# A change to a kernel

A Trainium2 kernel in Tile for eight cores. Each change is traced through the code before it is run; then its result is given, and at the end why.

## The inputs

From the reference program:

~~~python
D_MODEL = 1024
BATCH = 1
SEQ = 1024
DEPTH = 1
CHUNK = 64
EPS = 1e-6
CONV_CH = D_MODEL
CONV_WIDTH = 31
SGU_CH = D_MODEL
SGU_GROUPS = 8
SGU_GROUP_CH = SGU_CH // SGU_GROUPS
SGU_BLOCK = 128
IN_WIDTH = 2 * CONV_CH + 2 * SGU_CH + 2 * D_MODEL
PEER_HEADS = 8
PEER_N_KEYS = 128
PEER_N_EXPERTS = PEER_N_KEYS * PEER_N_KEYS
PEER_TOPK = 16
PEER_D_KEY = 256
PEER_D_HALF = PEER_D_KEY // 2
PEER_TOKEN_BLOCK = 128
kernel_name = "hybrid_conv_sgu_peer_adaln_block"
_drawn_inputs = setup_float32
def setup_float32(seed: int = 0) -> dict:
    key = jax.random.key(0)
    ks = jax.random.split(key, 24)
    f32 = jnp.float32
    L, D = DEPTH, D_MODEL
    def nrm(k, shape, scale):
        return jax.random.normal(k, shape, f32) * scale
    return {
        "x": nrm(ks[0], (BATCH, SEQ, D), 1.0),
        "c": nrm(ks[1], (BATCH, D), 1.0),
        "w_ada": nrm(ks[2], (L, D, 6 * D), 0.5 * D ** -0.5),
        "b_ada": nrm(ks[3], (L, 6 * D), 0.01),
        "g_norm1": 1.0 + nrm(ks[4], (L, D), 0.02),
        "w_in": nrm(ks[5], (L, D, IN_WIDTH), D ** -0.5),
        "conv_dw_w": nrm(ks[6], (L, CONV_WIDTH, CONV_CH), CONV_WIDTH ** -0.5),
        "conv_dw_b": nrm(ks[7], (L, CONV_CH), 0.01),
        "conv_ln_g": 1.0 + nrm(ks[8], (L, CONV_CH), 0.02),
        "conv_ln_b": nrm(ks[9], (L, CONV_CH), 0.01),
        "w_conv_out": nrm(ks[10], (L, CONV_CH, D), CONV_CH ** -0.5),
        "sgu_ln_g": 1.0 + nrm(ks[11], (L, SGU_CH), 0.02),
        "sgu_ln_b": nrm(ks[12], (L, SGU_CH), 0.01),
        "w_spatial": nrm(ks[13], (L, SGU_GROUPS, SGU_BLOCK, SGU_BLOCK), SGU_BLOCK ** -0.5),
        "b_spatial": 1.0 + nrm(ks[14], (L, SGU_GROUPS, SGU_BLOCK), 0.02),
        "w_sgu_out": nrm(ks[15], (L, SGU_CH, D), SGU_CH ** -0.5),
        "w_out": nrm(ks[16], (L, D, D), D ** -0.5),
        "g_norm2": 1.0 + nrm(ks[17], (L, D), 0.02),
        "w_query": nrm(ks[18], (L, D, PEER_HEADS * PEER_D_KEY), D ** -0.5),
        "sub_keys": nrm(ks[19], (L, PEER_HEADS, 2, PEER_N_KEYS, PEER_D_HALF), PEER_D_HALF ** -0.5),
        "expert_u": nrm(ks[20], (L, PEER_N_EXPERTS, D), D ** -0.5),
        "expert_v": nrm(ks[21], (L, PEER_N_EXPERTS, D), 1.0),
        "g_final": 1.0 + nrm(ks[22], (D,), 0.02),
    }
def setup_float32(seed=0):
    import zlib
    import numpy as np
    out = dict(_drawn_inputs(seed))
    spreads = {}
    factors = {'g_norm1': 3.98,
     'conv_dw_b': 64.0,
     'conv_ln_g': 200.0,
     'conv_ln_b': 200.0,
     'sgu_ln_g': 99.017,
     'sgu_ln_b': 200.0,
     'b_spatial': 85.835,
     'g_final': 22.046,
     'g_norm2': 46.895}
    for name, (base, spread) in spreads.items():
        noise = np.random.default_rng([zlib.crc32(name.encode()), seed]).standard_normal(out[name].shape)
        drawn = base * np.exp(spread * noise) if base else spread * noise
        out[name] = jnp.asarray(drawn.astype(out[name].dtype))
    for name, factor in factors.items():
        out[name] = (out[name] * factor).astype(out[name].dtype)
    return out
def setup_inputs():
    return {k: jnp.asarray(v).astype(jnp.bfloat16) for k, v in setup_float32(0).items()}
~~~

## The kernel

This version passes the check below. Parts that the changes do not touch are left out, as marked.

~~~python
from concourse import mybir
import concourse.bass as bass
from concourse.masks import make_identity
from concourse.kernels.custom_comms.mesh import tile_mesh_einops_device
BF = mybir.dt.bfloat16
F32 = mybir.dt.float32
U32 = mybir.dt.uint32
ALU = mybir.AluOpType
ACT = mybir.ActivationFunctionType
AX = mybir.AxisListType
EIGHT = ("core_a", "core_b", "hbm")
GROUPS = [list(range(8))]
EPS = 1e-6
DVE_TAPS = 15
ND = 96
NS = 32
STEPS = 32
PT = 48
GT = 7
GS = 10
SPANS = ((0, 48, 64), (48, 32, 0), (80, 16, 64), (96, 32, 32))
def input_shard_spec():
    return {
        "conv_dw_w": (None, None, EIGHT),
        "conv_dw_b": (None, EIGHT),
    }
def kernel(tc, ins, outs):
    nc = tc.nc
    V, S, T = nc.vector, nc.scalar, nc.tensor
    pid = nc.sync.partition_id()
    def a2a(out, in_, pattern):
        tile_mesh_einops_device(tc, out, in_, rearrange=pattern, replica_groups=GROUPS)
    def gather(out, in_, pattern):
        tile_mesh_einops_device(tc, out, in_, repeat=pattern, replica_groups=GROUPS)
    with tc.sbuf_pool(name="sb", bufs=1) as pool, tc.psum_pool(name="ps", bufs=1) as pp, \
            tc.manual_schedule(engines={mybir.EngineType.PE, mybir.EngineType.SP, mybir.EngineType.DVE, mybir.EngineType.Activation, mybir.EngineType.Pool}):
        def t2(shape, dtype=BF, name="t2"):
            return pool.tile(shape, dtype, name=name, tag="t2k", bufs=8)
        def t4(shape, dtype=F32, name="t4"):
            return pool.tile(shape, dtype, name=name, tag="t4k", bufs=4)
        def mm(shape, dtype=F32, name="mm"):
            return pp.tile(shape, dtype, name=name, tag="mm", bufs=6)
        def sm(shape, dtype=F32, name="sm"):
            return pp.tile(shape, dtype, name=name, tag="sm", bufs=2)
        def keep(shape, dtype, name):
            return pool.tile(shape, dtype, name=name)
# ... lines 47 to 59 left out
        def rsqrt(out, in_, scale=1.0):
            n, f = out.shape
            V.tensor_scalar(out=out, in0=in_, scalar1=scale, scalar2=EPS, op0=ALU.mult, op1=ALU.add)
            nc.gpsimd.tensor_tensor(out=out, in0=out, in1=mhalf[0:n, 0:f], op=ALU.pow)
        epsb = keep([128, 1], F32, "epsb")
        nc.gpsimd.memset(epsb[:], EPS)
        def rsqrt_act(out, in_):
            S.activation(out=out, in_=in_, func=ACT.Sqrt, bias=epsb[0:out.shape[0], :])
            V.reciprocal(out, out)
# ... lines 69 to 72 left out
        DEP = mybir.DependencyInfo(mybir.DependencyClass.Sync, mybir.DependencyReason.DATA)
        def load(out, in_, after=None):
            d = nc.sync.dma_start(out=out, in_=in_)
            if after is not None:
                tc.add_manual_dep(d.ins, after.ins.name, DEP, reason="keep the exchange's path free")
            if len(issued) >= 4:
                tc.add_manual_dep(d.ins, issued[-4].ins.name, DEP, reason="pace the loads")
            issued.append(d)
        def rows(eng, tile_, dst, ap, n):
            eng.dma_start(out=tile_[dst:dst + n, :], in_=ap.rearrange("o (r c) -> (o r) c", c=128))
        rows(nc.sync, cr, 0, ins["c"][:, :], 8)
        rows(S, br, 0, ins["g_norm1"][:, :], 8)
        xt = pool.tile([128, 8, 1024], BF, name="xt", tag="s16a")
        wada = pool.tile([128, 8, 768], BF, name="wada", tag="wada")
        wav = ins["w_ada"][0].rearrange("(k p) c -> p k c", p=128)
        win = pool.tile([128, 6, 8, 128], BF, name="win", tag="gr0")
        wiv = ins["w_in"][0].rearrange("(k p) (s g c) -> p s k g c", p=128, s=6, g=8)
        def load_x(i, eng_load):
            eng_load(xt[:, i, :], ins["x"][0, i * 128:(i + 1) * 128, :])
        def load_win(s_, eng_load):
            eng_load(win[:, s_], wiv[:, s_, :, bass.ds(pid, 1), :].rearrange("p k o c -> p k (o c)"))
        def plain(o, i):
            nc.sync.dma_start(out=o, in_=i)
# ... lines 96 to 106 left out
        UT = pool.tile([128, 8, 2048], BF, name="UT", tag="s32u")
        sgu = pool.tile([128, 8, 1024], BF, name="sgu", tag="s32q")
# ... lines 109 to 116 left out
        S.activation(out=th[:], in_=cv[:], func=ACT.Tanh, scale=0.5)
        cs = keep([128, 8], F32, "cs")
        V.scalar_tensor_tensor(out=cs[:], in0=th[:], scalar=1.0, in1=cv[:], op0=ALU.add, op1=ALU.mult)
        c2 = keep([128, 8, 2], BF, "c2")
        V.tensor_scalar(out=c2[:, :, 0], in0=cs[:], scalar1=0.5, scalar2=None, op0=ALU.mult)
        V.scalar_tensor_tensor(out=c2[:, :, 1], in0=cs[:], scalar=0.5, in1=c2[:, :, 0], op0=ALU.mult, op1=ALU.subtract)
        ssq = keep([128, 8], F32, "ssq")
        rr = keep([128, 8], F32, "rr")
        def stats(i, act):
            junk = UT[:, i, 0:1024]
            if act:
                S.activation(out=junk, in_=xt[:, i, :], func=ACT.Square, accum_out=ssq[:, i:i + 1])
            else:
                V.scalar_tensor_tensor(out=junk, in0=xt[:, i, :], scalar=1.0, in1=xt[:, i, :],
                                       op0=ALU.mult, op1=ALU.mult, accum_out=ssq[:, i:i + 1])
        def diag(qt):
            cl = slice(2 * qt, 2 * qt + 2)
            nc.gpsimd.tensor_scalar(out=rr[:, cl], in0=ssq[:, cl], scalar1=1.0 / 1024, scalar2=EPS, op0=ALU.mult, op1=ALU.add)
            nc.gpsimd.tensor_tensor(out=rr[:, cl], in0=rr[:, cl], in1=mhalf[:, 0:2], op=ALU.pow)
            for i in (2 * qt, 2 * qt + 1):
                nc.gpsimd.tensor_scalar(out=dr[:, i, :], in0=ident[:], scalar1=rr[:, i:i + 1], scalar2=None, op0=ALU.mult)
        nT = pool.tile([128, 8, 1024], BF, name="nT", tag="s16b")
        def xhat_mm(qt):
            res = []
            for h in range(4):
                ps = mm([128, 2, 256], name="xps")
                for k in (0, 1):
                    for i in range(2):
                        T.matmul(ps[:, k, i * 128:(i + 1) * 128], lhsT=xt[:, 2 * qt + i, (2 * h + k) * 128:(2 * h + k + 1) * 128],
                                 rhs=dr[:, 2 * qt + i, :], start=True, stop=True)
                res.append(ps)
            return res
        def xhat_out(qt, pss):
            for k in (0, 2, 1, 3, 4, 6, 5, 7):
                dst = nT[:, k, qt * 256:(qt + 1) * 256]
                ps = pss[k // 2][:, k % 2, :]
                if k // 2 % 2 == 0:
                    S.activation(out=dst, in_=ps, func=ACT.Identity, scale=sc1[:, k:k + 1], bias=modT[:, k:k + 1])
                else:
                    V.tensor_scalar(out=dst, in0=ps, scalar1=sc1[:, k:k + 1], scalar2=modT[:, k:k + 1],
                                    op0=ALU.mult, op1=ALU.add)
        modT = keep([128, 48], F32, "modT")
        modb = keep([128, 6], F32, "modb")
        def modulation(j0, nj):
            mps = sm([128, nj, 2], name="mps")
            for j in range(nj):
                for k in range(8):
                    T.matmul(mps[:, j, :], lhsT=wada[:, k, (j0 + j) * 128:(j0 + j + 1) * 128], rhs=c2[:, k, :],
                             start=(k == 0), stop=(k == 7))
            return mps
        def modulation_out(mps, j0, nj):
            ml = keep([128, nj], F32, "modl%d" % j0)
            V.tensor_reduce(out=ml[:], in_=mps[:], axis=AX.X, op=ALU.add)
            V.tensor_tensor(out=modb[:, j0:j0 + nj], in0=ml[:], in1=vc[:, 8 + j0:8 + j0 + nj], op=ALU.add)
        def modulation_send(j0, nj):
            gather(modT[:, 8 * j0:8 * (j0 + nj)].rearrange("p (r j) -> p r j", r=8), modb[:, j0:j0 + nj], "R p j -> S p R j")
        stats(0, True)
        stats(1, False)
        diag(0)
        bps0 = sm([128, 14], BF, name="bps0")
# ... lines 177 to 189 left out
        load_x(7, load)
        stats(2, True)
        stats(3, False)
        diag(1)
        load(wada[:, :, 256:768], wav[:, :, bass.ds(pid * 512 + 2048, 512)])
# ... lines 195 to 207 left out
        uring = pool.tile([128, 6, 1024], BF, name="uring", tag="wada")
        uraw = []
        euv = ins["expert_u"].rearrange("o (r i p) d -> (o r) i p d", r=8, p=128)
        def load_u(n):
            for i in range(len(uraw), min(len(uraw) + n, done_u[0] + 6, 16)):
                u_ = uring[:, i % 6, :]
                load(u_, euv[bass.ds(pid, 1), i].rearrange("o p d -> (o p) d"))
                uraw.append(u_)
        done_u = [0]
        def u_transposes(n, pick=lambda i: True, hold=False, get=None, between=()):
            between = list(between)
            held = []
            for i in range(done_u[0], min(done_u[0] + n, 16)):
                load_u(i + 1 - len(uraw) if i >= len(uraw) else 0)
                ps = (get or sm)([128, 8, 128], BF, name="ups")
                for k in range(8):
                    if between:
                        between.pop(0)()
                    T.transpose(ps[:, k, :], uraw[i][:, k * 128:(k + 1) * 128], ident[:])
                held.append((i, ps, pick(i)))
                if not hold:
                    u_out(held)
                    held = []
                done_u[0] += 1
            return held
        def u_out(held):
            for i, ps, act in held:
                if act:
                    S.activation(out=UT[:, :, i * 128:(i + 1) * 128], in_=ps[:], func=ACT.Copy)
                else:
                    V.tensor_copy(UT[:, :, i * 128:(i + 1) * 128], ps[:])
        wcs = pool.tile([128, 2, 8, 1024], BF, name="wcs", tag="s32w")
# ... lines 240 to 242 left out
        V.scalar_tensor_tensor(out=sc1[:], in0=modT[:, 8:16], scalar=1.0, in1=vc[:, 0:8], op0=ALU.add, op1=ALU.mult)
        g1h = keep([128, 8], F32, "g1h")
        sc2 = keep([128, 8], F32, "sc2")
        zp = t4([128, 30 + 1024], BF, name="zp")
        V.memset(zp[:, 0:30], 0.0)
        def pT(s_, hf):
            ps = mm([128, 512], name="pps")
            for k in range(8):
                T.matmul(ps[:], lhsT=win[:, s_, k, :], rhs=nT[:, k, hf * 512:(hf + 1) * 512], start=(k == 0), stop=(k == 7))
            return ps
        def pq(s_, qt):
            ps = mm([128, 256], name="pq")
            for k in range(8):
                T.matmul(ps[:], lhsT=win[:, s_, k, :], rhs=nT[:, k, qt * 256:(qt + 1) * 256], start=(k == 0), stop=(k == 7))
            return ps
        def zgate(qt):
            pg = pq(1, qt)
            return pg
        def ztanh(pg):
            tg = t2([128, 256], F32, name="tg")
            S.activation(out=tg[:], in_=pg[:], func=ACT.Tanh, scale=0.5)
            return tg
        def zval(qt, tg):
            pv = pq(0, qt)
            V.scalar_tensor_tensor(out=zp[:, 30 + qt * 256:30 + (qt + 1) * 256], in0=tg[:], scalar=1.0, in1=pv[:],
                                   op0=ALU.add, op1=ALU.mult)
        acc = t4([128, 1024], F32, name="acc")
        first = 31 - DVE_TAPS
        def dve_taps(pairs):
            for hf, k in pairs:
                ah = acc[:, hf * 512:(hf + 1) * 512]
                src = zp[:, k + hf * 512:k + hf * 512 + 512]
                if k == first:
                    V.tensor_scalar(out=ah, in0=src, scalar1=dwh[:, k:k + 1], scalar2=dwb, op0=ALU.mult, op1=ALU.add)
                else:
                    V.scalar_tensor_tensor(out=ah, in0=src, scalar=dwh[:, k:k + 1], in1=ah, op0=ALU.mult, op1=ALU.add)
        xhat_out(0, early)
        def warm_up(n):
            spin = mm([128, 128], name="spin")
            for i in range(n):
                T.matmul(spin[:], lhsT=zero[:], rhs=ident[:], start=True, stop=True)
        warm_up(14)
        pg0 = zgate(0)
        early = xhat_mm(1)
        stats(4, True)
        tg0 = ztanh(pg0)
        stats(5, False)
        diag(2)
        xhat_out(1, early)
        zval(0, tg0)
        pg1 = zgate(1)
        stats(6, True)
        stats(7, False)
        diag(3)
        early = xhat_mm(2)
# ... lines 298 to 304 left out
        V.tensor_scalar(out=dwh[:], in0=vt[:, 0:31], scalar1=0.5, scalar2=None, op0=ALU.mult)
        dwb, lng, lnb, gn2, gfin = vt[:, 31:32], vt[:, 32:40], vt[:, 40:48], vt[:, 48:56], vt[:, 56:64]
        zval(1, tg1)
        mpsb = modulation(2, 4)
        load_u(6)
        for q in range(8):
            load(wcs[:, 1, q:q + 1], wsv[:, q:q + 1])
        for q in range(8):
            load(wcs[:, 0, q:q + 1], wcv[:, q:q + 1])
        early = xhat_mm(3)
        pg2 = zgate(2)
# ... lines 316 to 322 left out
        modulation_out(mpsb, 2, 4)
        modulation_send(2, 4)
        dg = sgu[:, 6:8, :].rearrange("p a b -> p (a b)")[:, 0:first * 128].rearrange("p (k c) -> p k c", k=first)
        vs = t2([128, 8, 128], name="vs")
        for q in range(2):
            ps = mm([128, 4, 128], name="vps_")
            for i in range(4):
                for k in range(8):
                    T.matmul(ps[:, i, :], lhsT=nT[:, k, (4 * q + i) * 128:(4 * q + i + 1) * 128], rhs=win[:, 3, k, :],
                             start=(k == 0), stop=(k == 7))
            S.activation(out=vs[:, 4 * q:4 * q + 4, :], in_=ps[:], func=ACT.Copy)
            for k in range(q * first // 2, (q + 1) * first // 2):
                S.activation(out=dg[:, k, :], in_=ident[:], func=ACT.Copy, scale=dwh[:, k:k + 1])
        vps2 = sm([128, 32], BF, name="vps2")
        T.transpose(vps2[:], vr[32:64, :], ident[32:64, 32:64])
        S.activation(out=vt[:, 32:64], in_=vps2[:], func=ACT.Copy)
        nc.gpsimd.memset(wsr[0:64, :, 64:128], 0.0)
        vrx = t2([128, 8, 128], name="vrx")
        a2a(vrx[:], vs[:], "R p S f -> S p R f")
        us = t2([128, 8, 128], name="us")
        for hf in range(2):
            ps = pT(2, hf)
            S.activation(out=us[:].rearrange("p a b -> p (a b)")[:, hf * 512:(hf + 1) * 512], in_=ps[:], func=ACT.Copy)
        ur = t2([128, 8, 128], name="ur")
        a2a(ur[:], us[:], "R p S f -> S p R f")
        def conv_mm(hf):
            ps = mm([128, 512], name="cps")
            for k in range(first):
                T.matmul(ps[:], lhsT=dg[:, k, :], rhs=zp[:, k + hf * 512:k + hf * 512 + 512], start=(k == 0), stop=(k == first - 1))
            return ps
        zs = t2([128, 8, 128], name="zs")
        def conv_out(hf, ps):
            V.tensor_tensor(out=zs[:].rearrange("p a b -> p (a b)")[:, hf * 512:(hf + 1) * 512], in0=ps[:],
                            in1=acc[:, hf * 512:(hf + 1) * 512], op=ALU.add)
        h0 = [(0, k) for k in range(first + 4, 31)]
        h1 = [(1, k) for k in range(first, 31)]
        both = [x for pr in zip(h0, h1) for x in pr]
        dve_taps(both[:14])
        c0 = conv_mm(0)
        vflat = vrx[:].rearrange("p a b -> p (a b)")
        st6 = keep([128, 2, 6], F32, "st6")
        for q in range(2):
            V.bn_stats(out=st6[:, q, :], in_=vflat[:, q * 512:(q + 1) * 512])
        mv = keep([128, 2], F32, "mv")
        V.bn_aggr(out=mv[:], in_=st6[:])
        vrs = keep([128, 1], F32, "vrs")
        rsqrt(vrs[:], mv[:, 1:2])
        dve_taps(both[14:])
        conv_out(0, c0)
        vh = t2([128, 1024], name="vh")
        V.tensor_scalar(out=vh[:], in0=vflat, scalar1=mv[:, 0:1], scalar2=vrs[:], op0=ALU.subtract, op1=ALU.mult)
        V.tensor_tensor(out=vh[:], in0=vh[:], in1=gB, op=ALU.mult)
        vl = t2([128, 1024], name="vl")
        V.tensor_tensor(out=vl[:], in0=vh[:], in1=bB, op=ALU.add)
        wps = sm([128, 8, 128], BF, name="wps")
        for g in range(8):
            T.transpose(wps[:, g, :], wsr[:, g, :], ident[:])
        wsT = t2([128, 8, 128], name="wsT")
        S.activation(out=wsT[:], in_=wps[:], func=ACT.Copy)
        xps = sm([128, 8, 128], BF, name="xops")
        for k in range(8):
            T.transpose(xps[:, k, :], xo[:, k * 128:(k + 1) * 128], ident[:])
        xoT = t2([128, 8, 128], name="xoT")
        S.activation(out=xoT[:], in_=xps[:], func=ACT.Copy)
        c1 = conv_mm(1)
        dve_taps(h1[len(h0):])
        conv_out(1, c1)
        V.tensor_scalar(out=g1h[:], in0=modT[:, 16:24], scalar1=0.5, scalar2=None, op0=ALU.mult)
        V.scalar_tensor_tensor(out=sc2[:], in0=modT[:, 32:40], scalar=1.0, in1=gn2, op0=ALU.add, op1=ALU.mult)
        zr = t2([128, 8, 128], name="zr")
        wo = pool.tile([128, 8, 1024], BF, name="wo", tag="s16a")
        wov = ins["w_out"][0].rearrange("(k p) c -> p k c", p=128)
        gs_ = pool.tile([128, 8, 2, 128], BF, name="gs_", tag="t4k", bufs=4)
        def gates(s_):
            for hf in range(2):
                ps = pT(s_, hf)
                S.activation(out=gs_[:, 4 * hf:4 * hf + 4, s_ - 4, :], in_=ps[:].rearrange("p (a b) -> p a b", a=4),
                             func=ACT.Tanh, scale=0.5)
        gates(4)
        for q in range(8):
            load(wo[:, q:q + 1], wov[:, q:q + 1])
        gr = pool.tile([128, 8, 2, 128], BF, name="gr", tag="t4k", bufs=4)
        a2a(zr[:], zs[:], "R p S f -> S p R f")
        identf = keep([128, 128], F32, "identf")
        V.tensor_copy(identf[:], ident[:])
        gt = t2([128, 8, 128], name="gt")
        for q in range(2):
            ps = mm([128, 4, 128], name="mixps")
            for i in range(4):
                g = 4 * q + i
                T.matmul(ps[:, i, :], lhsT=vl[:, g * 128:(g + 1) * 128], rhs=wsT[:, g, :], start=True, stop=True)
            mx = t2([128, 4, 128], name="mx")
            V.tensor_tensor(out=mx[:], in0=ps[:], in1=bsB.rearrange("p (g i) -> p g i", g=8)[:, 4 * q:4 * q + 4, :], op=ALU.add)
            got_gt = V.tensor_tensor(out=gt[:, 4 * q:4 * q + 4, :], in0=mx[:], in1=ur[:, 4 * q:4 * q + 4, :], op=ALU.mult)
        gates(5)
        a2a(gr[:].rearrange("p r s f -> p r (s f)"), gs_[:].rearrange("p r s f -> p r (s f)"), "R p S f -> S p R f")
        zq = t2([128, 8, 128], name="zq")
        S.activation(out=zq[:, 0:4, :], in_=zr[:, 0:4, :], func=ACT.Square)
        V.tensor_tensor(out=zq[:, 4:8, :], in0=zr[:, 4:8, :], in1=zr[:, 4:8, :], op=ALU.mult)
        S.activation(out=warm[:], in_=mhalf[:, 0:1], func=ACT.Silu)
        skr = t4([128, 16, 128], BF, name="skr")
        load(skr[:], ins["sub_keys"][0].rearrange("h p k d -> k (h p) d"), after=got_gt)
        load_u(3)
        wq = pool.tile([128, 8, 2048], BF, name="wq", tag="s32q")
        wqv = ins["w_query"][0].rearrange("(k p) c -> p k c", p=128)
        for q in range(3):
            load(wq[:, q], wqv[:, q])
        sps = mm([128, 2], name="sps")
        for k in range(8):
            T.matmul(sps[:, 0:1], lhsT=zr[:, k, :], rhs=ones[:, 0:1], start=(k == 0), stop=(k == 7))
        for k in range(8):
            T.matmul(sps[:, 1:2], lhsT=zq[:, k, :], rhs=ones[:, 0:1], start=(k == 0), stop=(k == 7))
        held = u_transposes(2, hold=True)
        mu = keep([128, 2], F32, "mu")
        V.tensor_copy(mu[:], sps[:])
        var = keep([128, 1], F32, "var")
        V.scalar_tensor_tensor(out=var[:], in0=mu[:, 0:1], scalar=mu[:, 0:1], in1=mu[:, 1:2], op0=ALU.mult, op1=ALU.subtract)
        V.tensor_scalar(out=var[:], in0=var[:], scalar1=0.0, scalar2=None, op0=ALU.min)
        rs = keep([128, 1], F32, "rs")
        rsqrt(rs[:], var[:], -1.0)
        dz = t2([128, 2, 128], F32, name="dz")
        V.tensor_scalar(out=dz[:, 0, :], in0=identf[:], scalar1=mu[:, 0:1], scalar2=rs[:], op0=ALU.mult, op1=ALU.mult)
        S.activation(out=dz[:, 1, :], in_=identf[:], func=ACT.Copy, scale=rs[:])
        u_out(held)
        mb = t4([128, 8, 128], F32, name="mb")
        def proj(q, w, src):
            ps = mm([128, 4, 128], name="prj")
            for i in range(4):
                for k in range(8):
                    T.matmul(ps[:, i, :], lhsT=w[:, k, (4 * q + i) * 128:(4 * q + i + 1) * 128], rhs=src[:, k, :],
                             start=(k == 0), stop=(k == 7))
            return ps
        pb = [proj(0, wcs[:, 1], gt)]
        u_transposes(1)
        bps = mm([128, 2, 128], name="bps")
        T.matmul(bps[:], lhsT=onef[:], rhs=dz[:], start=True, stop=True)
        pb.append(proj(1, wcs[:, 1], gt))
        held = u_transposes(2, lambda i: False, hold=True)
        load_u(2)
        for q in range(3, 6):
            load(wq[:, q], wqv[:, q])
        zh = t4([128, 8, 128], F32, name="zh")
        z2 = t2([128, 8, 128], name="z2")
        for q in range(4):
            kk = slice(2 * q, 2 * q + 2)
            V.tensor_tensor(out=zh[:, kk, :], in0=zr[:, kk, :], in1=bps[:, 1:2, :].to_broadcast([128, 2, 128]), op=ALU.mult)
            V.tensor_tensor(out=zh[:, kk, :], in0=zh[:, kk, :], in1=bps[:, 0:1, :].to_broadcast([128, 2, 128]), op=ALU.subtract)
            for k in (2 * q, 2 * q + 1):
                S.activation(out=z2[:, k, :], in_=zh[:, k, :], func=ACT.Silu, scale=lng[:, k:k + 1], bias=lnb[:, k:k + 1])
        for q in range(2):
            V.scalar_tensor_tensor(out=mb[:, 4 * q:4 * q + 4, :], in0=gr[:, 4 * q:4 * q + 4, 1, :], scalar=1.0, in1=pb[q][:],
                                   op0=ALU.add, op1=ALU.mult)
        u_out(held)
        S.activation(out=warm[:], in_=onef[:, 0:1], func=ACT.Sqrt)
        mg = t2([128, 8, 128], name="mg")
        for q in range(2):
            ps = proj(q, wcs[:, 0], z2)
            tm = t2([128, 4, 128], F32, name="tm")
            V.scalar_tensor_tensor(out=tm[:], in0=gr[:, 4 * q:4 * q + 4, 0, :], scalar=1.0, in1=ps[:], op0=ALU.add, op1=ALU.mult)
            V.tensor_tensor(out=mg[:, 4 * q:4 * q + 4, :], in0=tm[:], in1=mb[:, 4 * q:4 * q + 4, :], op=ALU.add)
        skT = t4([128, 16, 128], BF, name="skT")
        for q in range(2):
            ps = sm([128, 8, 128], BF, name="skps")
            for i in range(8):
                T.transpose(ps[:, i, :], skr[:, 8 * q + i, :], ident[:])
            if q:
                V.tensor_copy(skT[:, 8:16, :], ps[:])
            else:
                S.activation(out=skT[:, 0:8, :], in_=ps[:], func=ACT.Copy)
        u_transposes(2, lambda i: i % 2 == 0)
        load_u(6)
        for q in range(6, 8):
            load(wq[:, q], wqv[:, q])
        hT = keep([128, 8, 128], F32, "hT")
        hq = t2([128, 8, 128], name="hq")
        for q in range(2):
            ps = proj(q, wo[:], mg)
            for i in range(4):
                k = 4 * q + i
                V.scalar_tensor_tensor(out=hT[:, k, :], in0=ps[:, i, :], scalar=g1h[:, k:k + 1], in1=xoT[:, k, :],
                                       op0=ALU.mult, op1=ALU.add)
                if q:
                    S.activation(out=hq[:, k, :], in_=hT[:, k, :], func=ACT.Square)
            if not q:
                S.activation(out=hq[:, 0:4, :], in_=hT[:, 0:4, :], func=ACT.Square)
        held = u_transposes(2, lambda i: i % 2 == 0, hold=True)
        warm_up(6)
        rps = mm([128, 1], name="rps")
        for k in range(8):
            T.matmul(rps[:], lhsT=hq[:, k, :], rhs=ones[:, 0:1], start=(k == 0), stop=(k == 7))
        warm_up(7)
        r2 = keep([128, 1], F32, "r2")
        rsqrt_act(r2[:], rps[:])
        S.activation(out=warm[:], in_=mhalf[:, 0:1], func=ACT.Gelu_apprx_tanh)
        more = u_transposes(1, hold=True, get=mm)
        warm_up(3)
        dn = t2([128, 128], F32, name="dn")
        V.tensor_scalar(out=dn[:], in0=identf[:], scalar1=r2[:], scalar2=None, op0=ALU.mult)
        nps = mm([128, 128], name="nps")
        T.matmul(nps[:], lhsT=onef[:], rhs=dn[:], start=True, stop=True)
        more += u_transposes(1, lambda i: False, hold=True, get=mm)
        warm_up(7)
        n2f = t4([128, 8, 128], F32, name="n2f")
        n2 = t2([128, 8, 128], name="n2")
        for q in range(4):
            kk = slice(2 * q, 2 * q + 2)
            V.tensor_tensor(out=n2f[:, kk, :], in0=hT[:, kk, :], in1=nps[:].unsqueeze(1).to_broadcast([128, 2, 128]), op=ALU.mult)
            for k in (2 * q, 2 * q + 1):
                if k not in (3, 5, 7):
                    S.activation(out=n2[:, k, :], in_=n2f[:, k, :], func=ACT.Identity, scale=sc2[:, k:k + 1], bias=modT[:, 24 + k:25 + k])
                else:
                    V.tensor_scalar(out=n2[:, k, :], in0=n2f[:, k, :], scalar1=sc2[:, k:k + 1], scalar2=modT[:, 24 + k:25 + k],
                                    op0=ALU.mult, op1=ALU.add)
        n2a = pool.tile([128, 8, 8, ND], BF, name="n2a", tag="s16b")
        gather(n2a[:], n2[:, :, 0:ND], "R p k t -> S p R k t")
        n2x = t2([128, 8, 4, NS], name="n2x")
        nc.gpsimd.tensor_copy(n2x[:], n2[:, :, ND:128].unsqueeze(2).to_broadcast([128, 8, 4, NS]))
        key = pool.tile([128, 16, 128], U32, name="key", tag="s16a")
        keyf = key[:].bitcast(F32)
        def scores(q, qT):
            ss = mm([128, 4, 128], name="scps")
            for i in range(4):
                T.matmul(ss[:, i, :], lhsT=qT[:, i, :], rhs=skT[:, 4 * q + i, :], start=True, stop=True)
            V.scalar_tensor_tensor(out=key[:, 4 * q:4 * q + 4, :], in0=ss[:].bitcast(U32), scalar=0xFFFFFF80,
                                   in1=jiota[:].unsqueeze(1).to_broadcast([128, 4, 128]),
                                   op0=ALU.bitwise_and, op1=ALU.bitwise_or)
            cs_ = range(4 * q, 4 * q + 4)
            for c in cs_:
                V.max(out=tv[:, c, 0:8], in_=keyf[:, c, :])
            for c in cs_:
                V.match_replace(out=keyf[:, c, :], in_to_replace=tv[:, c, 0:8], in_values=keyf[:, c, :], imm_value=-3.0e38)
            for c in cs_:
                V.max(out=tv[:, c, 8:16], in_=keyf[:, c, :])
        topk = pool.tile([128, 2400], U32, name="topk", tag="gr0")
        used = [0]
        def carve(a, b, dtype):
            n = a * b
            ap = topk[:, used[0]:used[0] + n]
            used[0] += n
            if dtype != U32:
                ap = ap.bitcast(dtype)
            return ap.rearrange("p (a b) -> p a b", a=a)
        tv = carve(16, 16, F32)
        pend = None
        for q in range(4):
            ps = mm([128, 4, 128], name="qps")
            if q == 0:
                load_u(6)
                more += u_transposes(1, lambda i: False, hold=True, get=mm, between=[
                    lambda k=k, ps=ps: T.matmul(ps[:, 0, :], lhsT=wq[:, k, 0:128], rhs=n2[:, k, :], start=(k == 0), stop=(k == 7))
                    for k in range(8)])
                u_out(held)
                u_out(more)
            for i in range(1 if q == 0 else 0, 4):
                c = 4 * q + i
                for k in range(8):
                    T.matmul(ps[:, i, :], lhsT=wq[:, k, c * 128:(c + 1) * 128], rhs=n2[:, k, :], start=(k == 0), stop=(k == 7))
            if pend is not None:
                scores(q - 1, pend)
            qT = t2([128, 4, 128], name="qT")
            S.activation(out=qT[:], in_=ps[:], func=ACT.Copy)
            pend = qT
        Vt = pool.tile([128, 16, 1024], BF, name="Vt", tag="s32q")
        vv = ins["expert_v"].rearrange("o (r i p) d -> p (o r) i d", r=8, p=128)
        for q in range(8):
            load(Vt[:, 2 * q:2 * q + 2, :], vv[:, bass.ds(pid, 1), 2 * q:2 * q + 2, :].rearrange("p o i d -> p (o i) d"))
        ga_ = pool.tile([128, 16384], BF, name="ga_", tag="s32w")
        ga = ga_[:, 0:16 * 8 * ND].rearrange("p (i r t) -> p i r t", i=16, r=8)
        def phase_a(st):
            i, th_ = divmod(st, 2)
            ps = mm([128, 4, ND], name="aps")
            for k in range(8):
                T.matmul(ps[:], lhsT=UT[:, k, i * 128:(i + 1) * 128], rhs=n2a[:, 4 * th_:4 * th_ + 4, k, 0:ND],
                         start=(k == 0), stop=(k == 7))
            S.activation(out=ga[:, i, 4 * th_:4 * th_ + 4, :], in_=ps[:], func=ACT.Gelu_apprx_tanh)
        u_transposes(1)
        scores(3, pend)
        u_transposes(1)
        phase_a(0)
        n2r = t2([128, 8, 128], name="n2r")
        for st in range(1, GT):
            phase_a(st)
            if st < 3:
                u_transposes(1)
            if st in (2, 3):
                ps = mm([128, 4, 128], name="nrp")
                for i in range(4):
                    T.matmul(ps[:, i, :], lhsT=n2x[:, 4 * (st - 2) + i].rearrange("p j t -> p (j t)"), rhs=ident[:], start=True, stop=True)
                S.activation(out=n2r[:, 4 * (st - 2):4 * (st - 2) + 4, :], in_=ps[:], func=ACT.Copy)
        tvu = tv.bitcast(U32)
        ix = carve(16, 16, U32)
        V.tensor_scalar(out=ix, in0=tvu, scalar1=127, scalar2=None, op0=ALU.bitwise_and)
        val = carve(16, 16, U32)
        V.tensor_scalar(out=val, in0=tvu, scalar1=0xFFFFFF80, scalar2=None, op0=ALU.bitwise_and)
        ixh = carve(8, 16, U32)
        ixv = ix.rearrange("p (h two) j -> p h two j", two=2)
        valv = val.bitcast(F32).rearrange("p (h two) j -> p h two j", two=2)
        V.tensor_scalar(out=ixh, in0=ixv[:, :, 0, :], scalar1=7, scalar2=None, op0=ALU.logical_shift_left)
        cand = carve(8, 50, F32)
        ce = carve(8, 50, U32)
        def candidates(out, first_, second, op):
            off = 0
            for a, nb in ((0, 16), (1, 8), (2, 5), (3, 4), (4, 3)):
                V.tensor_tensor(out=out[:, :, off:off + nb], in0=first_[:, :, a:a + 1].to_broadcast([128, 8, nb]),
                                in1=second[:, :, 0:nb], op=op)
                off += nb
            for a in (5, 6, 7):
                V.tensor_tensor(out=out[:, :, off:off + 2], in0=first_[:, :, a:a + 1].to_broadcast([128, 8, 2]),
                                in1=second[:, :, 0:2], op=op)
                off += 2
            V.tensor_tensor(out=out[:, :, off:off + 8], in0=first_[:, :, 8:16],
                            in1=second[:, :, 0:1].to_broadcast([128, 8, 8]), op=op)
        candidates(cand, valv[:, :, 0, :], valv[:, :, 1, :], ALU.add)
        candidates(ce, ixh, ixv[:, :, 1, :], ALU.bitwise_or)
        m1 = keep([128, 8], F32, "m1")
        V.tensor_scalar(out=m1[:], in0=cand[:, :, 0], scalar1=1.0, scalar2=None, op0=ALU.add)
        V.tensor_tensor(out=cand, in0=cand, in1=m1[:].unsqueeze(2).to_broadcast([128, 8, 50]), op=ALU.subtract)
        V.scalar_tensor_tensor(out=ce, in0=cand.bitcast(U32), scalar=0xFFFFC000, in1=ce,
                               op0=ALU.bitwise_and, op1=ALU.bitwise_or)
        cef = ce.bitcast(F32)
        kv = carve(8, 16, F32)
        for h in range(8):
            V.max(out=kv[:, h, 0:8], in_=cef[:, h, :])
        for h in range(8):
            V.match_replace(out=cef[:, h, :], in_to_replace=kv[:, h, 0:8], in_values=cef[:, h, :], imm_value=-3.0e38)
        for h in range(8):
            V.max(out=kv[:, h, 8:16], in_=cef[:, h, :])
        kvu = kv.bitcast(U32)
        d2 = carve(8, 16, U32)
        V.tensor_scalar(out=d2, in0=kvu, scalar1=0xFFFFC000, scalar2=None, op0=ALU.bitwise_and)
        e1 = carve(8, 16, U32)
        V.tensor_scalar(out=e1, in0=kvu, scalar1=0x3F80, scalar2=7, op0=ALU.bitwise_and, op1=ALU.logical_shift_right)
        e2 = carve(8, 16, U32)
        V.tensor_scalar(out=e2, in0=kvu, scalar1=127, scalar2=None, op0=ALU.bitwise_and)
        trio = keep([128, 3, 128], BF, "trio")
        V.tensor_copy(trio[:, 0, :], e1.rearrange("p h j -> p (h j)"))
        V.tensor_copy(trio[:, 1, :], e2.rearrange("p h j -> p (h j)"))
        ex = carve(8, 16, F32)
        S.activation(out=ex, in_=d2.bitcast(F32), func=ACT.Exp, bias=1.0)
        esum = keep([128, 8], F32, "esum")
        V.tensor_reduce(out=esum[:], in_=ex, axis=AX.X, op=ALU.add)
        einv = keep([128, 8], F32, "einv")
        V.reciprocal(einv[:], esum[:])
        V.tensor_tensor(out=trio[:, 2, :].rearrange("p (h j) -> p h j", h=8), in0=ex,
                        in1=einv[:].unsqueeze(2).to_broadcast([128, 8, 16]), op=ALU.mult)
        pick = t2([128, 4, 128], name="pick")
        nc.gpsimd.memset(pick[:], 0.0)
        for j in range(4):
            nc.gpsimd.tensor_copy(pick[:, j, j * NS:(j + 1) * NS], ident[:, ND:128])
        sel = keep([128, NS], BF, "sel")
        nc.gpsimd.tensor_copy(sel[:], ident[:, 0:NS])
        for j in range(1, 4):
            nc.gpsimd.tensor_tensor(out=sel[:], in0=sel[:], in1=ident[:, j * NS:(j + 1) * NS], op=ALU.add)
        iot = t2([128, 128, 8], name="iot")
        nc.gpsimd.iota(iot[:], pattern=[[1, 128], [0, 8]], base=0, channel_multiplier=0, allow_small_or_imprecise_dtypes=True)
        for st in range(GT, GS):
            phase_a(st)
        tps = sm([128, 3, 128], BF, name="tps")
        for i in range(3):
            T.transpose(tps[:, i, :], trio[:, i, :], ident[:])
        triT = keep([128, 3, 128], BF, "triT")
        sxp = mm([128, 3, STEPS], name="sxp")
        for j in range(4):
            T.matmul(sxp[:], lhsT=pick[:, j, :], rhs=trio[:].rearrange("p r (s j) -> p r s j", j=4)[:, :, :, j],
                     start=(j == 0), stop=(j == 3))
        sx = keep([128, 3, STEPS], F32, "sx")
        V.tensor_copy(sx[:], sxp[:])
        sidx = keep([128, STEPS], U32, "sidx")
        V.scalar_tensor_tensor(out=sidx[:], in0=sx[:, 0, :], scalar=128.0, in1=sx[:, 1, :], op0=ALU.mult, op1=ALU.add)
        V.tensor_copy(triT[:], tps[:])
        gt_early = pool.tile([128, 8192], BF, name="gt_early", tag="gr0")
        chunk_span = [p for p in range(3) for _ in range(SPANS[p][1] // 8)]
        def gate_view(ap, p):
            return ap.rearrange("p (r i t) -> p r i t", r=8, i=16)
        Gr = [gate_view(gt_early[:, 0:6144], 0), gate_view(ga_[:, 16 * 8 * ND:], 1), gate_view(gt_early[:, 6144:], 2)]
        Gsend = []
        gv = pool.tile([128, 8, 1024], BF, name="gv", tag="s16a")
        def send_g(p, dst):
            a2a(dst.rearrange("p r i t -> p r (i t)"), Gsend[p].rearrange("p (s i) t -> p s (i t)", s=8), "R p S f -> S p R f")
        def one_hots(ch):
            t0 = ch * 8
            oa = t2([128, 128, 8], name="oa")
            ob = t2([128, 128, 8], name="ob")
            def bc(r):
                return triT[:, r, t0:t0 + 8].unsqueeze(1).to_broadcast([128, 128, 8])
            V.tensor_tensor(out=oa[:], in0=iot[:], in1=bc(0), op=ALU.is_equal)
            V.tensor_tensor(out=ob[:], in0=iot[:], in1=bc(1), op=ALU.is_equal)
            V.tensor_tensor(out=ob[:], in0=ob[:], in1=bc(2), op=ALU.mult)
            return oa, ob
        def gate_chunk(ch, oa, ob):
# ... lines 713 to 715 left out
            if c0 == 0:
                if p == 0:
                    gw = pool.tile([128, 128, n], BF, name="gw", tag="wada")
                    Gsend.append(gw[:])
                else:
                    Gsend.append(gv[:, 4 * p - 4:4 * p - 4 + n // 8, :].rearrange("p a b -> p (a b)").rearrange("p (j t) -> p j t", t=n))
            for q in range(2):
                ps = mm([128, 4, 128], name="gps")
                for t in range(4):
                    T.matmul(ps[:, t, :], lhsT=ob[:, :, q * 4 + t], rhs=oa[:, :, q * 4 + t], start=True, stop=True)
                l0 = c0 * 8 + q * 4
                S.activation(out=Gsend[p][:, :, l0:l0 + 4], in_=ps[:].rearrange("p t j -> p j t"), func=ACT.Copy)
            if c0 == n // 8 - 1:
                send_g(p, Gr[p])
        def gate_mult(p, i):
            t0, n, _ = SPANS[p]
            V.tensor_tensor(out=ga[:, i, :, t0:t0 + n], in0=ga[:, i, :, t0:t0 + n],
                            in1=Gr[p][:, :, i, :], op=ALU.mult)
        def fetch(dst, table, st):
            nc.gpsimd.indirect_dma_start(out=dst, out_offset=None, in_=ins[table][0],
                                         in_offset=bass.IndirectOffsetOnAxis(ap=sidx[:, st:st + 1], axis=0))
# ... lines 737 to 740 left out
        def fetch_u(n):
            for st in range(nxt[0], min(nxt[0] + n, STEPS)):
                if st % 2 == 0:
                    t_ = t4([128, 2, 1024], BF, name="urow")
                    urows[st], urows[st + 1] = t_[:, 0], t_[:, 1]
                fetch(urows[st], "expert_u", st)
                nxt[0] += 1
        hdone = [0]
        def dot(n, by_dve=False):
            for st in range(nxt[1], min(nxt[1] + n, STEPS)):
                r_ = urows.pop(st)
# ... lines 752 to 762 left out
        def weigh(groups):
            if groups > hdone[0]:
                g = slice(4 * hdone[0], 4 * groups)
                n = g.stop - g.start
                hdone[0] = groups
                S.activation(out=hs[:, g], in_=dots[:, g], func=ACT.Gelu_apprx_tanh)
                V.tensor_tensor(out=hs[:, g], in0=hs[:, g], in1=sx[:, 2, g], op=ALU.mult)
                V.tensor_tensor(out=hsel[:, g, :], in0=sel[:].unsqueeze(1).to_broadcast([128, n, NS]),
                                in1=hs[:, g].unsqueeze(2).to_broadcast([128, n, NS]), op=ALU.mult)
        def vslot(st):
            return vslots[st % 24]
        def fetch_v(n):
            for st in range(nxt[2], min(nxt[2] + n, STEPS)):
                fetch(vslot(st), "expert_v", st)
                nxt[2] += 1
        NCH = ND // 8
# ... lines 779 to 785 left out
        for st in range(GS, 32):
            phase_a(st)
            if st in chunk_at:
# ... lines 789 to 792 left out
                if ch == 5:
                    vbuf2 = pool.tile([128, 6, 1024], BF, name="vbuf2", tag="wada")
# ... lines 795 to 797 left out
                if ch == 11:
                    vslots += [gv[:, i, :] for i in (4, 5)]
            if st >= GS + 2 and st not in (14, 21, 25, 27, 28):
                dot(1, st % 3 == 0)
            if st > 21:
# ... lines 803 to 808 left out
        post = pool.tile([128, 16384], BF, name="post", tag="s32u")
        vslots += [post[:, 6144 + i * 1024:7168 + i * 1024] for i in range(10)]
        yx = sm([128, 8, NS], name="yx")
        def sparse_v(c):
            if c == 0:
                T.matmul(yx[:], lhsT=zero[:], rhs=Vt[:, 0, 0:8 * NS], start=True, stop=False, skip_group_check=True)
            for st in range(4 * c, 4 * c + 4):
                for k in range(8):
                    T.matmul(yx[:, k, :], lhsT=vslot(st)[:, k * 128:(k + 1) * 128], rhs=hsel[:, st, :],
                             start=False, stop=(st == STEPS - 1), skip_group_check=True)
        fin_state = {}
        fin_all = pool.tile([128, 1024], BF, name="fin_all")
        fa_all = pool.tile([128, 8, 1024], BF, name="fa_all", tag="s16b")
        def ysend(p, k0, nk):
            t0, n, _ = SPANS[p]
            o = t0 * 64 + k0 * 8 * n
            return post[:, o:o + nk * 8 * n].rearrange("p (s k t) -> p s k t", s=8, k=nk)
        def exchange(p, k0, nk):
            t0, n, _ = SPANS[p]
            o = t0 * 64 + k0 * 8 * n
            yr = gt_early[:, o:o + 8 * nk * n].rearrange("p (r k t) -> p r k t", r=8, k=nk)
            a2a(yr.rearrange("p r k t -> p r (k t)"), ysend(p, k0, nk).rearrange("p s k t -> p s (k t)"), "R p S f -> S p R f")
            return yr
        def residual(p, src, k0, nk):
            t0, n, _ = SPANS[p]
            ks = slice(k0, k0 + nk)
            bc = [128, nk, n]
            if p not in fin_state:
                fin_state[p] = (pool.tile([128, 8, PT], BF, name="hg", bufs=2)[:, :, 0:n], pool.tile([128, 8, PT], BF, name="fq", bufs=2)[:, :, 0:n])
            hg, fq = fin_state[p]
            xs = t2([128, 512], F32, name="xs")[:, 0:nk * n].rearrange("p (k t) -> p k t", k=nk)
            got = None
            if p < 3:
                got = V.tensor_reduce(out=xs, in_=src.rearrange("p r k t -> p k t r"), axis=AX.X, op=ALU.add)
                src = xs
            V.tensor_tensor(out=xs, in0=src, in1=modT[:, 40 + k0:40 + k0 + nk].unsqueeze(2).to_broadcast(bc), op=ALU.mult)
            V.tensor_tensor(out=xs, in0=xs, in1=hT[:, ks, t0:t0 + n], op=ALU.add)
            S.activation(out=fq[:, ks, :], in_=xs, func=ACT.Square)
            V.tensor_tensor(out=hg[:, ks, :], in0=xs, in1=gfin[:, ks].unsqueeze(2).to_broadcast(bc), op=ALU.mult)
            return got
        def norm(p):
            hg, fq = fin_state[p]
            n = SPANS[p][1]
            fps = mm([n, 1], name="fps")
            for k in range(8):
                T.matmul(fps[:], lhsT=fq[:, k, :], rhs=ones[:, 0:1], start=(k == 0), stop=(k == 7))
            fr = pool.tile([PT, 1], F32, name="fr", bufs=2)[0:n]
            rsqrt_act(fr, fps[:])
            oa_, ob_ = mm([n, 5, 128], BF, name="ops_"), mm([n, 3, 128], BF, name="ops_")
            for k in range(8):
                T.transpose(oa_[:, k, :] if k < 5 else ob_[:, k - 5, :], hg[:, k, :], ident[:])
            fin_state[p] = (oa_, ob_, fr)
        def finish(p):
            oa_, ob_, fr = fin_state[p]
            t0, n, base = SPANS[p]
            fin, fa = fin_all[base:base + n], fa_all[base:base + n]
            V.tensor_scalar(out=fin[:, 0:640], in0=oa_[:].rearrange("p k d -> p (k d)"), scalar1=fr, scalar2=None, op0=ALU.mult)
            S.activation(out=fin[:, 640:1024], in_=ob_[:].rearrange("p k d -> p (k d)"), func=ACT.Copy, scale=fr)
            gather(fa, fin, "R p f -> S p R f")
        def store(p, after=None):
            t0, n, base = SPANS[p]
            d = nc.sync.dma_start(out=outs[0][0].rearrange("(r t) d -> t r d", r=8)[t0:t0 + n], in_=fa_all[base:base + n])
            if after is not None:
                tc.add_manual_dep(d.ins, after.ins.name, DEP, reason="keep the exchange's path free")
        def v_step(p, k, nk):
            t0, n, _ = SPANS[p]
            ps = mm([128, 8, n], name="yps")
            for i in range(16):
                T.matmul(ps[:], lhsT=Vt[:, i, k * 128:(k + 1) * 128], rhs=ga[:, i, :, t0:t0 + n], start=(i == 0), stop=(i == 15))
            S.activation(out=ysend(p, k // nk * nk, nk)[:, :, k % nk, :], in_=ps[:], func=ACT.Copy)
            if p < 2:
                gate_mult(p + 1, 2 * k)
                gate_mult(p + 1, 2 * k + 1)
# ... lines 882 to 890 left out
        S.activation(out=warm[:], in_=onef[:, 0:1], func=ACT.Sqrt)
# ... lines 892 to 929 left out
~~~

## The check

Each version is built for the chip and then run in the instruction-level simulator with its race detector on. The run must end, and the outputs must be finite and agree with the reference within bounds. A version can fail by a data race, a semaphore race, a deadlock, NaN or inf, wrong values, a read of memory that it has not written, or a refusal by the build. The simulator fills memory that was never written with NaN and refuses most reads of bytes that still belong to an earlier tile. Tile gives a tile its slot at its first write; tiles of one tag take their slots in the order in which the code first writes them, while other ready work may be reordered; a deadlock over slots is found when the kernel is built.

## Change 1, to the kernel above

~~~diff
--- before.py
+++ after.py
@@ -417,7 +417,7 @@
         gates(5)
         a2a(gr[:].rearrange("p r s f -> p r (s f)"), gs_[:].rearrange("p r s f -> p r (s f)"), "R p S f -> S p R f")
         zq = t2([128, 8, 128], name="zq")
-        S.activation(out=zq[:, 0:4, :], in_=zr[:, 0:4, :], func=ACT.Square)
+        V.tensor_tensor(out=zq[:, 0:4, :], in0=zr[:, 0:4, :], in1=zr[:, 0:4, :], op=ALU.mult)
         V.tensor_tensor(out=zq[:, 4:8, :], in0=zr[:, 4:8, :], in1=zr[:, 4:8, :], op=ALU.mult)
         S.activation(out=warm[:], in_=mhalf[:, 0:1], func=ACT.Silu)
         skr = t4([128, 16, 128], BF, name="skr")
@@ -433,6 +433,7 @@
         for k in range(8):
             T.matmul(sps[:, 1:2], lhsT=zq[:, k, :], rhs=ones[:, 0:1], start=(k == 0), stop=(k == 7))
         held = u_transposes(2, hold=True)
+        more = u_transposes(1, lambda i: False, hold=True, get=mm)
         mu = keep([128, 2], F32, "mu")
         V.tensor_copy(mu[:], sps[:])
         var = keep([128, 1], F32, "var")
@@ -443,7 +444,6 @@
         dz = t2([128, 2, 128], F32, name="dz")
         V.tensor_scalar(out=dz[:, 0, :], in0=identf[:], scalar1=mu[:, 0:1], scalar2=rs[:], op0=ALU.mult, op1=ALU.mult)
         S.activation(out=dz[:, 1, :], in_=identf[:], func=ACT.Copy, scale=rs[:])
-        u_out(held)
         mb = t4([128, 8, 128], F32, name="mb")
         def proj(q, w, src):
             ps = mm([128, 4, 128], name="prj")
@@ -452,13 +452,9 @@
                     T.matmul(ps[:, i, :], lhsT=w[:, k, (4 * q + i) * 128:(4 * q + i + 1) * 128], rhs=src[:, k, :],
                              start=(k == 0), stop=(k == 7))
             return ps
-        pb = [proj(0, wcs[:, 1], gt)]
-        u_transposes(1)
         bps = mm([128, 2, 128], name="bps")
         T.matmul(bps[:], lhsT=onef[:], rhs=dz[:], start=True, stop=True)
-        pb.append(proj(1, wcs[:, 1], gt))
-        held = u_transposes(2, lambda i: False, hold=True)
-        load_u(2)
+        pb = [proj(q, wcs[:, 1], gt) for q in range(2)]
         for q in range(3, 6):
             load(wq[:, q], wqv[:, q])
         zh = t4([128, 8, 128], F32, name="zh")
@@ -473,6 +469,7 @@
             V.scalar_tensor_tensor(out=mb[:, 4 * q:4 * q + 4, :], in0=gr[:, 4 * q:4 * q + 4, 1, :], scalar=1.0, in1=pb[q][:],
                                    op0=ALU.add, op1=ALU.mult)
         u_out(held)
+        u_out(more)
         S.activation(out=warm[:], in_=onef[:, 0:1], func=ACT.Sqrt)
         mg = t2([128, 8, 128], name="mg")
         for q in range(2):
@@ -489,22 +486,22 @@
                 V.tensor_copy(skT[:, 8:16, :], ps[:])
             else:
                 S.activation(out=skT[:, 0:8, :], in_=ps[:], func=ACT.Copy)
-        u_transposes(2, lambda i: i % 2 == 0)
+        u_transposes(2, lambda i: i % 2 == 0, get=mm)
         load_u(6)
         for q in range(6, 8):
             load(wq[:, q], wqv[:, q])
         hT = keep([128, 8, 128], F32, "hT")
         hq = t2([128, 8, 128], name="hq")
-        for q in range(2):
-            ps = proj(q, wo[:], mg)
-            for i in range(4):
-                k = 4 * q + i
-                V.scalar_tensor_tensor(out=hT[:, k, :], in0=ps[:, i, :], scalar=g1h[:, k:k + 1], in1=xoT[:, k, :],
+        for k0, nk in ((0, 4), (4, 2), (6, 2)):
+            ps = mm([128, nk, 128], name="prj")
+            for i in range(nk):
+                for k in range(8):
+                    T.matmul(ps[:, i, :], lhsT=wo[:, k, (k0 + i) * 128:(k0 + i + 1) * 128], rhs=mg[:, k, :],
+                             start=(k == 0), stop=(k == 7))
+            for i in range(nk):
+                V.scalar_tensor_tensor(out=hT[:, k0 + i, :], in0=ps[:, i, :], scalar=g1h[:, k0 + i:k0 + i + 1], in1=xoT[:, k0 + i, :],
                                        op0=ALU.mult, op1=ALU.add)
-                if q:
-                    S.activation(out=hq[:, k, :], in_=hT[:, k, :], func=ACT.Square)
-            if not q:
-                S.activation(out=hq[:, 0:4, :], in_=hT[:, 0:4, :], func=ACT.Square)
+            S.activation(out=hq[:, k0:k0 + nk, :], in_=hT[:, k0:k0 + nk, :], func=ACT.Square)
         held = u_transposes(2, lambda i: i % 2 == 0, hold=True)
         warm_up(6)
         rps = mm([128, 1], name="rps")
~~~

### Trace

1. The diff, hunk by hunk.
 - Hunk 1: `zq[:, 0:4, :]` is squared on the vector engine instead of the scalar engine (t2k tile, SBUF).
 - Hunk 2: adds `more = u_transposes(1, lambda i: False, hold=True, get=mm)`, one tile of tag `mm`.
 - Hunk 3: the early `u_out(held)` goes.
 - Hunk 4: removes `u_transposes(1)`, `held = u_transposes(2, ...)` and `load_u(2)`. `bps` now comes before both `proj` calls.
 - Hunk 5: adds `u_out(more)` after `u_out(held)`.
 - Hunk 6: `u_transposes(2, ..., get=mm)` replaces the `sm` form. The `wo` projection is split into tiles of 4, 2 and 2 columns, and the squares are grouped.

2. Hunk 1. Both inputs are `zr[:, 0:4, :]`, bf16 in SBUF, and the output is bf16 in SBUF. The two inputs start in the same quadrant because they are the same bytes. The two vector instructions write disjoint halves 0:4 and 4:8. The `sps` matmuls read all eight through tile dependencies. The Silu warm-up on the scalar engine does not touch `zq`. This is legal.

3. Do the PSUM slots of `sm` (2) jam now that `held` lives longer? `held = u_transposes(2, hold=True)` takes both. The next `sm` request in program order is `skps`, after `u_out(held)`. Nothing between asks for `sm`: `more` uses `mm`, and so do `bps` and `proj`. `u_out(held)` is two scalar copies (default pick is True) queued behind the Silu instructions. Those wait on `zh`, which waits on `bps` and `rs`, none of which needs an `sm` slot. There is no cycle.

4. Do the `mm` slots (6) jam? First writes run in the order `sps`, `ups` (more), `bps`, `prj` 0, `prj` 1, then `prj` for `z2`. That is six. `sps` is freed by `V.tensor_copy(mu[:], sps[:])`, `bps` by the `zh` loop, and `prj` 0 and 1 by the `mb` loop. The `ups` tile is freed by `u_out(more)`, a vector copy queued after the `mb` loop. The second `z2` projection reuses the oldest slot, `sps`, long freed. Earlier `mm` tiles such as `mixps` and the `gates` tiles are evacuated by instructions queued before these. A bf16 tile of 8 x 128 is 2048 bytes, one bank, so it fits.

5. The split projection. Columns: k0=0, nk=4 covers 0..3; k0=4 covers 4,5; k0=6 covers 6,7. Each column uses `start=(k == 0)` and `stop=(k == 7)` with its own 128 columns, and the groups in a bank run one after another. The Trainium skill says that a matmul with the first flag clears the bank's written-bits, not its data, so a finished column keeps its values. `hT` is written for each k, then `hq[:, k0:k0 + nk, :]` squares exactly those. All eight columns of `hq` are written before `rps` reads them.

6. The transposes carry a counter: `done_u`. Every call handles `range(done_u[0], min(done_u[0] + n, 16))`, so calls must add up to 16 for `UT` to be full. The visible calls before the change are 2 (held), 1, 2 (held), 2 (after `skT`), 2 (held), 1 (more), 1 (more), 1 (in q == 0), 1, 1, and two from `if st < 3` with st = 1 and 2. The sum is 2+1+2+2+2+1+1+1+1+1+2 = 16, exactly the table.

7. After the change: 2 (held), 1 (more), 2 (`get=mm`), 2 (held), 1, 1, 1 (q == 0), 1, 1, 2. The sum is 14. Three were removed and one was added, so i = 14 and i = 15 are never reached by the visible calls.

8. Could a left-out line make up two? `done_u = [0]` is set in the printed text. The gap at 298 to 304 must hold `tg1`, the third `xhat_out`, and the setup of `vt` and `dwh`. The gap at 316 to 322 must hold the last gate pieces, `zval` for quarters 2 and 3, and the first four taps of half 0, because `h0` starts at `first + 4`. Each gap is seven lines and these needs roughly fill it, but the lines are not shown. A late call is also unlikely, since `gw` takes tag `wada` from `uring` once the gate chunks begin. The exact 16 in the old text points to no hidden call; the no-op `load_u(3)` at done 0 is a weak sign the other way.

9. The ring under the new counts, starting from done 0. `load_u(6)` loads 0..5; `load_u(3)` adds none, since the limit is done + 6 = 6. Transposes 0,1,2 then 3,4 use loaded rows, done = 5. `load_u(6)` loads up to row 10. Transposes 5,6 then 7 and 8 bring done to 9. In q == 0, `load_u(6)` loads up to row 14, and transpose 9 runs with the eight `between` matmuls. Then 10, 11, 12 and 13. Row 14 was loaded and row 15 never. Each ring reload follows the transposes of the row six earlier, and Tile orders that reuse, so the ring itself is clean.

10. Who writes `UT[:, :, 1792:2048]`? `u_out` writes `i * 128:(i + 1) * 128`, so i = 13 ends at column 1792. The only other printed writer is `stats`, through `junk = UT[:, i, 0:1024]`, for i = 0..7; that covers columns 0 to 1023. Columns 1792 to 2047 of every k have no writer.

11. Who reads them? `phase_a(st)` takes `i, th_ = divmod(st, 2)` and uses `lhsT=UT[:, k, i * 128:(i + 1) * 128]`. At st = 0, i = 0, written. At st = 16, i = 8, columns 1024:1152, written. At st = 27, i = 13, ending at 1792, written. At st = 28, i = 14, columns 1792:1920, not written. The loop `for st in range(GS, 32)` reaches st = 28 to 31, so the first matmul of st = 28 reads memory without a writer.

12. The later `u_out(held)` and `u_out(more)` in q == 0 still see lists from the later calls: `held` is rebound by `u_transposes(2, ..., hold=True)`, and `more` by `u_transposes(1, hold=True, get=mm)`. The early lists have already been copied out by the calls in hunk 5 and both names are rebound after that, so nothing is copied twice and nothing held is lost. The shortage is in calls, not in copies.

13. Weighing. Slots, engine legality and the split projection all close. The count of transposes falls from 16 to 14, and the two last column blocks of `UT` are read at st = 28 onward on every schedule. The read comes before any NaN could reach an output, so a read of never-written memory is forecast as first. The remaining doubt is a hidden `u_transposes` call in an unseen line.

Verdict before the run: it reads memory that it has not written, or goes out of bounds (chance of passing: 9 in 100).

### Result

The version read memory that it had not written, or went out of bounds.

~~~text
concourse.bass_interp.WorkerFailure: Worker process crashed during simulation: 1 (exit code 1), 2 (exit code 1), 3 (exit code 1), 4 (exit code 1), 5 (exit code 1), 6 (exit code 1), 7 (exit code 1), 8 (exit code 1)
Worker 1 raised RuntimeError: Attempt to read data for sbuf tensor UT_141 (id: 20) accessed memory that's uninitialized
(The other workers' errors are in this exception's `raised`, and on stderr.)
~~~

## Trying a fix

Steps 7, 10 and 11 found this. The message's `UT_141` is `UT`, uninitialized in columns 1792:2048, because the calls total 14. Two transposes must return; the call after `skT` suits best, since it restores `done_u` to 7, as before the change, for every later call.

~~~diff
--- before.py
+++ after.py
@@ -487,5 +487,5 @@
             else:
                 S.activation(out=skT[:, 0:8, :], in_=ps[:], func=ACT.Copy)
-        u_transposes(2, lambda i: i % 2 == 0, get=mm)
+        u_transposes(4, lambda i: i % 2 == 0, get=mm)
         load_u(6)
         for q in range(6, 8):
~~~

Calls now total 16, so blocks 14 and 15 are written before st = 28. Rows 3 to 6 are transposed; row 6 is loaded inside the call, into the ring place that row 0 has left, and the following `load_u(6)` reaches row 12. The `mm` tiles are copied out at once. Later counts match the passing kernel. The main risk is a second fault in the reordered part that the crash hid. Chance of passing: 88 in 100.

The patched version passed the check.

The run confirms that two more requested transposes remove the uninitialized read; the patched version was not run on a chip. This cures the fault. It keeps the removals around the two `gt` projections, but four blocks in a row now stand between `skT` and the `wo` projection, and row 6 is loaded inside that call; the removed `load_u(2)` could be put back to fetch it earlier. The message names no column; "columns 1792:2048" comes from the count.

## Why change 1 failed

The rule is from the code: each block of `UT` that `phase_a` reads must be covered by the counts requested from `u_transposes` in calls that come before that read, since `done_u` advances by at most the count requested. Before the change the requests added up to exactly the 16 blocks that the loop over `st` reads, and each block's call came before its first read in `phase_a`. In the unrepaired version a chip would be harmed as well (not run): `ga[:, 14]` and `ga[:, 15]` would be computed from bytes that are not `expert_u`.

The trace in hindsight. The forecast was right. Steps 6, 7, 10 and 11 decided it, and they hold. Step 8 rested on left-out lines, and its guess at their contents remains unchecked; the failing run bears out that no hidden call filled the missing blocks, and two more blocks requested in one printed call were enough to pass. The slot and bank arguments of steps 3 to 5 concern lines that the patched version keeps, except that its call after `skT` now takes four `mm` tiles instead of two. Its pass does not settle those arguments for a chip.

To carry over. When a change moves or removes calls that advance a shared counter such as `done_u`, add up the requested counts before and after the change, and see that the calls ahead of each read request at least as many blocks as it needs, which is the index of the last block read plus one.
